# A change to a kernel

A Trainium2 kernel in raw Bass. Each change is traced through the code before it is run; then its result is given, and at the end why.

## The inputs

From the reference program:

~~~python
D_MODEL = 1024
BATCH = 1
SEQ = 2048
DEPTH = 1
GRID_W = 64
CTX_LEN = 256
ROPE_THETA = 10000.0
Q_BLOCK = 128
EPS = 1e-6
MLA_HEADS = 6
MLA_NOPE = 64
MLA_ROPE = 32
MLA_V = 64
MLA_Q_RANK = 256
MLA_KV_RANK = 128
GQA_HEADS = 6
GQA_KV_HEADS = 2
GQA_HEAD_DIM = 64
CONV_WIDTH = 256
D_FF = 4 * D_MODEL
MLA_OUT = MLA_HEADS * MLA_V
GQA_OUT = GQA_HEADS * GQA_HEAD_DIM
MIX_WIDTH = MLA_OUT + GQA_OUT + CONV_WIDTH
GQA_KV_W = GQA_KV_HEADS * GQA_HEAD_DIM
KV_COLS = MLA_KV_RANK + MLA_ROPE + 2 * GQA_KV_W
Q_COLS = MLA_Q_RANK + GQA_HEADS * GQA_HEAD_DIM
IN_COLS = KV_COLS + Q_COLS + 3 * CONV_WIDTH
ALPHA = (2.0 * DEPTH) ** 0.25
BETA = (8.0 * DEPTH) ** -0.25
N_MOD = 6
kernel_name = "hybrid_mla_gqa_shortconv_dit_trunk"
_drawn_inputs = setup_inputs
def setup_inputs(seed: int = 0) -> dict:
    key = jax.random.key(seed)
    ks = jax.random.split(key, 24)
    nrm = jax.random.normal
    f32 = jnp.float32
    d = D_MODEL
    return {
        "x": nrm(ks[0], (BATCH, SEQ, d), f32),
        "c": nrm(ks[1], (BATCH, d), f32),
        "ctx": nrm(ks[2], (BATCH, CTX_LEN, d), f32),
        "c_ctx": nrm(ks[3], (d,), f32),
        "w_ada": nrm(ks[4], (DEPTH, d, N_MOD * d), f32) * (0.5 * d ** -0.5),
        "b_ada": nrm(ks[5], (DEPTH, N_MOD * d), f32) * 0.01,
        "w_in": nrm(ks[6], (DEPTH, d, IN_COLS), f32) * d ** -0.5,
        "g_cq": 1.0 + 0.1 * nrm(ks[7], (DEPTH, MLA_Q_RANK), f32),
        "w_uq": nrm(ks[8], (DEPTH, MLA_Q_RANK, MLA_HEADS * (MLA_NOPE + MLA_ROPE)), f32) * MLA_Q_RANK ** -0.5,
        "g_ckv": 1.0 + 0.1 * nrm(ks[9], (DEPTH, MLA_KV_RANK), f32),
        "w_ukv": nrm(ks[10], (DEPTH, MLA_KV_RANK, MLA_HEADS * (MLA_NOPE + MLA_V)), f32) * MLA_KV_RANK ** -0.5,
        "g_qn": 1.0 + 0.1 * nrm(ks[11], (DEPTH, GQA_HEAD_DIM), f32),
        "g_kn": 1.0 + 0.1 * nrm(ks[12], (DEPTH, GQA_HEAD_DIM), f32),
        "w_conv": nrm(ks[13], (DEPTH, 3, CONV_WIDTH), f32) * 3.0 ** -0.5,
        "w_o": nrm(ks[14], (DEPTH, MIX_WIDTH, d), f32) * (BETA * MIX_WIDTH ** -0.5),
        "ln1_g": 1.0 + 0.1 * nrm(ks[15], (DEPTH, d), f32),
        "ln1_b": 0.02 * nrm(ks[16], (DEPTH, d), f32),
        "w_mlp1": nrm(ks[17], (DEPTH, d, D_FF), f32) * d ** -0.5,
        "w_mlp2": nrm(ks[18], (DEPTH, D_FF, d), f32) * (BETA * D_FF ** -0.5),
        "ln2_g": 1.0 + 0.1 * nrm(ks[19], (DEPTH, d), f32),
        "ln2_b": 0.02 * nrm(ks[20], (DEPTH, d), f32),
    }
def setup_inputs(seed=0):
    import zlib
    import numpy as np
    out = dict(_drawn_inputs(seed))
    spreads = {}
    factors = {'ctx': 8.0,
     'c_ctx': 8.0,
     'b_ada': 6.302,
     'g_cq': 8.0,
     'w_uq': 7.373,
     'g_ckv': 8.0,
     'g_qn': 8.0,
     'g_kn': 8.0,
     'ln1_b': 2.875,
     'ln2_b': 2.957}
    for name, (base, spread) in spreads.items():
        noise = np.random.default_rng([zlib.crc32(name.encode()), seed]).standard_normal(out[name].shape)
        drawn = base * np.exp(spread * noise) if base else spread * noise
        out[name] = __import__('jax').numpy.asarray(drawn.astype(out[name].dtype))
    for name, factor in factors.items():
        out[name] = (out[name] * factor).astype(out[name].dtype)
    return out
~~~

## The kernel

This version passes the check below. Parts that the changes do not touch are left out, as marked.

~~~python
from contextlib import ExitStack
import numpy as np
import concourse.bass as bass
from concourse import mybir
F32 = mybir.dt.float32
F32R = mybir.dt.float32r
ACT = mybir.ActivationFunctionType
ALU = mybir.AluOpType
AX = mybir.AxisListType
P = 128
D = 1024
T = 2048
# ... lines 13 to 17 left out
KT = KEYS // P
# ... lines 19 to 33 left out
QB = 512
NQB = T // QB
class Shared:
    pass
def need(eng, sem, value):
    if not isinstance(value, int) or value > 0:
        eng.wait_ge(sem, value)
# ... lines 41 to 43 left out
def stage_modulate(nc, g, a):
    with ExitStack() as ctx:
        sb = lambda n, s, d=F32: ctx.enter_context(nc.sbuf_tensor(n, s, d))
        sem = lambda n: early_semaphore(nc, g, n)
# ... lines 48 to 55 left out
        ps = ctx.enter_context(nc.psum_tensor("ada_ps", [P, 4, 512], F32))
# ... lines 57 to 95 left out
        def _(act):
# ... lines 97 to 99 left out
            nc.scalar.activation(g.minus_ident_r[:, :], g.ident[:, :], ACT.Copy, scale=-1.0).then_inc(e_done, 1)
            for k in range(KD):
                if k == BETWEEN:
                    act.wait_ge(w_used, KD)
                    nc.scalar.activation(row_sb[:, :], row_ps[:, :], ACT.Copy).then_inc(turn_step, 1)
                act.wait_ge(rows_in[k % ROWS], 16 * (k // ROWS + 1))
                nc.scalar.activation(g.w_hi[:, k], rows[k % ROWS], ACT.Copy).then_inc(w_hi_set, 1)
                if k == BETWEEN:
                    act.wait_ge(g.modulated, 1)
                    nc.scalar.activation(g.u_hi[:, :, :], g.xt[0][:, :, :], ACT.Copy).then_inc(g.uhi_set, 1)
# ... lines 110 to 165 left out
def stage_project(nc, g, a):
    with ExitStack() as ctx:
        mem = ctx.enter_context(ExitStack())
        sb = lambda n, s, d=F32: mem.enter_context(nc.sbuf_tensor(n, s, d))
        ps = lambda n, s: ctx.enter_context(nc.psum_tensor(n, s, F32))
        sem = lambda n: early_semaphore(nc, g, "p_" + n)
# ... lines 172 to 202 left out
        turned, hi_out, lo_out, stored = sem("turned"), sem("hi_out"), sem("lo_out"), sem("stored")
        v_set = sem("v_set")
# ... lines 205 to 209 left out
        STEPS_C, STEPS_X = 9, 11
# ... lines 211 to 216 left out
        def schedule(eng, split, work, out, in_halves=False, between=lambda: None, second_in=None):
# ... lines 218 to 241 left out
        def store_x(eng, n, done=stored, heads=True, conv=True):
            raw = lambda t: t.bitcast(F32)
            q = bass.ds((n - CT) * P, P)
            if heads:
                for part, (ta, tb) in enumerate(((a_hi, b_hi), (a_lo, b_lo))):
                    eng.dma_start(g.cq[part][:, :, q].rearrange("c p t -> p c t"), raw(ta[:, 1:3])).then_inc(done, 16)
                    eng.dma_start(g.qg[part][:, q].rearrange("(c p) t -> p c t", p=P), raw(tb[:, 1:4])).then_inc(done, 16)
# ... lines 249 to 251 left out
        def store_kv(eng, n, done=stored):
            raw = lambda t: t.bitcast(F32)
            tok = bass.ds(n * P, P)
            for part, (ta, tb, tk) in enumerate(((a_hi, b_hi, k_hi), (a_lo, b_lo, k_lo))):
                eng.dma_start(g.ckv[part][:, tok], raw(ta[:, 0])).then_inc(done, 16)
                eng.dma_start(g.kg[part][:, tok], raw(tb[:, 0])).then_inc(done, 16)
                eng.dma_start(g.kpe[part][:, tok], raw(tk[:, :])).then_inc(done, 16)
# ... lines 259 to 263 left out
        def _(sp):
# ... lines 265 to 273 left out
            def store(n, is_x):
                sp.wait_ge(hi_out, n + 1)
                sp.wait_ge(lo_out, n + 1)
                sp.wait_ge(v_set, n + 1)
# ... lines 278 to 291 left out
            for c in range(CT + TT - 3, CT + TT):
                if c == CT + TT - 2:
                    sp.wait_ge(ulo_set, CT + TT - 1)
                    for done, (at, w, _, _) in zip(w_up_in, EXPANSION):
                        sp.dma_start(at, w).then_inc(done, 16)
                step(0, c)
            sp.wait_ge(bank_done, banks_before(CT + TT))
            sp.wait_ge(stored, stores_before(CT + TT - 2))
# ... lines 300 to 304 left out
            for half, part in enumerate((slice(0, DH), slice(DH, P))):
                sp.dma_start(g.gq_first[part, :].bitcast(F32), g.qg[half][0:DH, 0:BLK]).then_inc(g.first_heads_in, 16)
# ... lines 307 to 310 left out
            sp.wait_ge(v_set, CT + TT)
            sp.wait_ge(stored, stores_before(CT + TT - 1))
        @block.scalar
        def _(act):
            def split(n, c, pair):
                act.wait_ge(modulated, n + 1)
                need(act, bank_done, banks_before(n - 1))
                nc.scalar.activation(u_hi[c % 2][:, :, :], xt[c % 2][:, :, :], ACT.Copy).then_inc(uhi_set, 1)
            def work(n, c, is_x):
                at, hs = banks_before(n), h[c % 2]
# ... lines 321 to 323 left out
                for b in range(banks):
                    act.wait_ge(bank_done, at + (b + 1))
                    c0, cn = BANKS[b]
                    nc.scalar.activation(hs[:, c0:c0 + cn], main[:, b, 0:cn], ACT.Copy).then_inc(bank_out, 1)
                act.wait_ge(bank_out, at + banks)
# ... lines 329 to 335 left out
            def out(n, c, is_x):
# ... lines 337 to 344 left out
                nc.scalar.activation(k_hi[:, :], tr_k[0:ROPE, 0:P], ACT.Copy).then_inc(hi_out, 1)
                nc.scalar.activation(v_st[:, :], h[c % 2][:, O_GV:O_GV + P], ACT.Copy).then_inc(v_set, 1)
            def between():
                for done, (at, _, hi, _) in zip(w_up_in, EXPANSION):
                    act.wait_ge(done, 16)
                    nc.scalar.activation(hi, at, ACT.Copy).then_inc(w_up_hi, 1)
# ... lines 351 to 353 left out
        def _(dve):
# ... lines 355 to 360 left out
            def work(n, c, is_x):
                if isinstance(n, int) and n == 0:
                    dve.wait_ge(tables_in, 48)
                at, seen = before(n, STEPS_C, STEPS_X), [0]
                def link(ins):
                    seen[0] += 1
                    ins.then_inc(step, 1)
                    dve.wait_ge(step, at + seen[0])
# ... lines 369 to 412 left out
            def between():
                for n, (at, _, hi, lo) in enumerate(EXPANSION):
                    dve.wait_ge(w_up_hi, n + 1)
                    nc.vector.tensor_tensor(lo, at, hi, ALU.subtract).then_inc(w_up_lo, 1)
# ... lines 417 to 494 left out
def open_expansion(nc, g):
# ... lines 496 to 498 left out
    g.raw = g.raw_rows[:, :, :].rearrange("p (q r) n -> p q (r n)", q=2).rearrange("p q (k f) -> p q k f", k=KD)
# ... lines 500 to 505 left out
    sb = lambda n, s, d=F32R: g.expansion.enter_context(nc.sbuf_tensor("e_" + n, s, d))
    g.gq_first = sb("gq_first", [P, BLK])
    g.ckv_hi, g.ckv_lo = sb("ckv_hi", [P, KEYS]), sb("ckv_lo", [P, KEYS])
    g.cq_hi, g.cq_lo = ([sb(f"cq_{part}{i}", [P, 2, QB]) for i in range(NQB)] for part in ("hi", "lo"))
    g.e_cs = [sb(f"cs{i}", [6 * 16, 2, QB], F32) for i in range(NQB)]
    sem = lambda n: g.expansion.enter_context(nc.semaphore("e_" + n))
    g.late_stored = sem("late_stored")
    g.first_heads_in = sem("first_heads_in")
    g.ckv_in = [sem(f"ckv_in{i}") for i in range(3)]
    g.cq_in, g.cs_in = [sem(f"cq_in{i}") for i in range(NQB)], [sem(f"cs_in{i}") for i in range(NQB)]
def load_ckv(eng, g, part, cols):
    for half, t in enumerate((g.ckv_hi, g.ckv_lo)):
        eng.dma_start(t[:, cols].bitcast(F32), g.ckv[half][:, cols]).then_inc(g.ckv_in[part], 16)
def load_cq(eng, g, b):
    for half, t in enumerate((g.cq_hi, g.cq_lo)):
        eng.dma_start(t[b][:, :, :].bitcast(F32), g.cq[half][:, :, b * QB:(b + 1) * QB].rearrange("c p t -> p c t")).then_inc(g.cq_in[b], 16)
def load_cs(eng, g, a, b):
    eng.dma_start(g.e_cs[b][:, :, :], a["cs_rope"][:, :, b * QB:(b + 1) * QB]).then_inc(g.cs_in[b], 16)
def stage_expand(nc, g, a):
    with ExitStack() as ctx:
        sb = lambda n, s, d=F32: ctx.enter_context(nc.sbuf_tensor("e_" + n, s, d))
        ps = lambda n, s: ctx.enter_context(nc.psum_tensor("e_" + n, s, F32))
        sem = lambda n: ctx.enter_context(nc.semaphore("e_" + n))
        ctx.enter_context(g.expansion)
        ckv_hi, ckv_lo, cq_hi, cq_lo, cs = g.ckv_hi, g.ckv_lo, g.cq_hi, g.cq_lo, g.e_cs
        uq_hi, uq_lo, ukv_hi, ukv_lo = g.uq_hi, g.uq_lo, g.ukv_hi, g.ukv_lo
        st_hi, st_lo = sb("st_hi", [P, 2, 3, QB], F32R), sb("st_lo", [P, 2, 3, QB], F32R)
        rt, ro = sb("rt", [6 * 16, 4, QB]), sb("ro", [6 * 16, 2, QB])
        ro_hi, ro_lo = sb("ro_hi", [6 * 16, 2, QB], F32R), sb("ro_lo", [6 * 16, 2, QB], F32R)
        VG = 6
        NVG = KT // VG
        v_out = sb("v_out", [P, 2, HM, VG, DH])
# ... lines 538 to 550 stand in the diff
        raw = lambda t: t.bitcast(F32)
        ITEMS = 6
        items_before = lambda b: b * ITEMS + 3
        ALONE = 10
        PLACES = [(0, "ring")] * ITEMS + [(0, "v")] * VG + [(1, "ring")] * ITEMS + [(1, "v")] * VG + [(2, "v")] * VG + [(3, "end")] * ALONE
# ... lines 556 to 562 stand in the diff
                sp.wait_ge(lo_set, items)
                for half, t in enumerate((st_hi, st_lo)):
                    sp.dma_start(dst[half][:, tok].rearrange("(c p) t -> p c t", p=P), raw(t[:, kind, :, 0:tok.stop - tok.start])).then_inc(st_stored[kind], 16)
            g.late_kv(sp)
            g.late_conv(sp)
            store_set(1, 3, g.kn, slice(0, CTX))
            sp.wait_ge(g.late_stored, 16 * LATE_STORES)
            load_ckv(sp, g, 2, slice(CTX + QB, KEYS))
# ... lines 571 to 595 stand in the diff
                act.wait_ge(tile_done, n + 1)
                need(act, st_stored[kind], 32 * former)
                nc.scalar.activation(st_hi[:, kind, c, 0:width], ring[:, c, 0:width], ACT.Copy).then_inc(hi_set, 1)
            def values(b, tiles):
                for t in tiles:
                    act.wait_ge(v_done, t + 1)
                    if b >= 2:
                        act.wait_ge(v_stored[b % 2], 16 * (b // 2))
                    nc.scalar.activation(v_out[:, b % 2, :, t % VG, :], v_ps[:, t % 2, 0:HM * DH].rearrange("p (h v) -> p h v", v=DH), ACT.Copy).then_inc(v_set, 1)
            for c in range(3):
                item(c, 1, c, 0, CTX)
# ... lines 607 to 618 stand in the diff
                pool.wait_ge(rope_mults, b + 1)
                need(pool, rope_lo, b)
                nc.gpsimd.tensor_tensor(ro[:, 0], rt[:, 0], rt[:, 1], ALU.subtract)
                nc.gpsimd.tensor_tensor(ro[:, 1], rt[:, 2], rt[:, 3], ALU.add).then_inc(rope_set, 1)
                pool.wait_ge(rope_hi, b + 1)
                need(pool, rope_stored, b * 32)
                nc.gpsimd.tensor_tensor(ro_lo[:, :, :], ro[:, :, :], ro_hi[:, :, :], ALU.subtract).then_inc(rope_lo, 1)
        @block.vector
        def _(dve):
            def item(n, kind, c, width=QB):
                dve.wait_ge(hi_set, n + 1)
                nc.vector.tensor_tensor(st_lo[:, kind, c, 0:width], ring[:, c, 0:width], st_hi[:, kind, c, 0:width], ALU.subtract).then_inc(lo_set, 1)
            def read_maxima(items):
                for c in items:
                    s, k = MAX_ITEMS[c]
                    dve.wait_ge(mx_done, c + 1)
                    nc.vector.reduce_max(g.mpart[0][:, s, k:k + 1], mx_bank(c)[:, 0:MAX_CHUNKS[k][1]], AX.X).then_inc(mx_read, 1)
# ... lines 636 to 644 stand in the diff
                need(dve, rope_set, b)
                dve.wait_ge(cs_in[b], 16)
                nc.vector.tensor_tensor(rt[:, 0], ev, cos, ALU.mult)
# ... lines 648 to 653 stand in the diff
                for n in range(VG):
                    read_maxima(maxima_at(b, "v", n))
            read_maxima(last_maxima)
        @block.tensor
        def _(pe):
            pe.wait_ge(ckv_in[0], 32)
            def products(out, parts):
                for q, (sh, sl, mh, ml) in enumerate(parts):
                    for m, (x, y) in enumerate(((sh, mh), (sh, ml), (sl, mh))):
                        mm = nc.tensor.matmul(out, x, y, start=(q == 0 and m == 0), stop=(q == len(parts) - 1 and m == 2))
                return mm
            def k_tile(n, c, col, width):
                need(pe, lo_set, n - 2)
                w, tok = slice(c * P, (c + 1) * P), slice(col, col + width)
                products(ring[:, c, 0:width], [(ukv_hi[:, w], ukv_lo[:, w], ckv_hi[:, tok], ckv_lo[:, tok])]).then_inc(tile_done, 1)
            def maxima(items):
                for c in items:
                    s, k = MAX_ITEMS[c]
# ... lines 672 to 680 stand in the diff
                k_tile(c, c, 0, CTX)
            def q_parts(b, c0):
# ... lines 683 to 695 stand in the diff
                    k_tile(items_before(b) + 3 + c, c, CTX + b * QB, QB)
                    maxima(maxima_at(b, "ring", 3 + c))
                for t in range(b * VG, (b + 1) * VG) if b < NVG else ():
                    need(pe, v_set, t - 1)
                    k = slice(t * P, (t + 1) * P)
                    products(v_ps[:, t % 2, 0:HM * DH], [(ckv_hi[:, k], ckv_lo[:, k], ukv_hi[:, 384:], ukv_lo[:, 384:])]).then_inc(v_done, 1)
                    maxima(maxima_at(b, "v", t % VG))
            maxima(last_maxima)
BLK = 2 * QB
MAX_CHUNKS = [(k, min(QB, KEYS - k)) for k in range(0, KEYS, QB)]
EARLY_KEYS = T
MAX_ITEMS = [(s, k) for late in range(2) for s in range(BLK // P) for k, (k0, width) in enumerate(MAX_CHUNKS) if late == (k0 + width > EARLY_KEYS)]
LOADS_REST, LOADS_FIRST = 7, 4
LOADS_G = LOADS_REST + 2
STRIPS = (slice(0, DH), slice(DH, P))
def load_keys(eng, g, h, done, keys=slice(0, KEYS)):
# ... lines 712 to 714 left out
def halves(rows, half):
    return rows.rearrange("p (b r n) -> p b r n", r=2, n=QB)[:, :, half, :]
def load_heads(eng, g, h, done):
    raw = lambda t: t.bitcast(F32)
    kv = h // (HG // HKV)
    rows, krows = slice(h * DH, (h + 1) * DH), slice(kv * DH, (kv + 1) * DH)
    for half, strip in enumerate(STRIPS):
        for part in range(2):
            eng.dma_start(raw(g.gq[strip, :, part, :]), halves(g.qg[part][rows], half)).then_inc(done, 16)
        eng.dma_start(raw(g.gk_ll[strip, :]), g.kg[1][krows]).then_inc(done, 16)
# ... lines 725 to 728 left out
def open_slots(nc, g):
# ... lines 730 to 742 left out
    sem = lambda n: g.ctx.enter_context(nc.semaphore("o_" + n))
# ... lines 744 to 751 left out
        for half in range(2):
# ... lines 753 to 756 left out
def stage_attend(nc, g, a):
    with ExitStack() as ctx:
# ... lines 759 to 761 left out
        ps = lambda n, s: ctx.enter_context(nc.psum_tensor("a_" + n, s, F32))
        sem = lambda n: ctx.enter_context(nc.semaphore("a_" + n))
        NBLK = T // BLK
        PER_HEAD = 2 * NBLK
        NSB = HM * PER_HEAD
        BATCH = 6
# ... lines 768 to 801 left out
        MXN = 3
# ... lines 803 to 812 left out
        def spots_of(b, kt):
# ... lines 814 to 816 left out
            for c in range(c0, c1):
                at = BATCH * ops * (c - c0) // max(c1 - c0 - 1, 1)
                step = min(at // ops, BATCH - 1)
                if batch * BATCH + step == kt:
                    spots.append((at - step * ops, c))
# ... lines 822 to 826 left out
        mem.close()
# ... lines 828 to 836 left out
        mx_done, mx_read, col_set, row_done, row_set = (sem(n) for n in ("mx_done", "mx_read", "col_set", "row_done", "row_set"))
# ... lines 838 to 844 left out
        ada_done, ada_set = sem("ada_done"), sem("ada_set")
        block = ctx.enter_context(nc.Block())
        raw = lambda t: t.bitcast(F32)
        SCALES = (float(QK) ** -0.5, float(DH) ** -0.5)
# ... lines 849 to 854 stand in the diff
            freed.extend(ends)
        banks(("row", 0), (row_set, rows_before(1)))
        for b in range(NSB):
            for kt in range(KT):
                for c in pairs_of(b, kt):
                    banks(("pair", c), *((mx_read, 2 * (c - NI) + n) for n in (1, 2)))
# ... lines 861 to 871 left out
        def bank(key, n=0):
            return mx[:, (bank_of[key] + n) % MXN, :]
        def bank_free(eng, key, n=0):
            former = bank_of[key] + n - MXN
            if former >= 0:
                eng.wait_ge(*freed[former])
        @block.sync
        def _(sp):
            for n in range(4):
                sp.dma_start(raw(rk_hh[ROPE * n:ROPE * (n + 1), :]), g.kpe[0]).then_inc(in_mh, 16)
            for strip in STRIPS:
                sp.dma_start(raw(rk_lm[strip.start:strip.start + ROPE, :]), g.kpe[1]).then_inc(in_ml, 16)
            def load_m(h):
                rows = slice(h * NOPE, (h + 1) * NOPE)
                def queries(strip, half, which, first, source, done):
                    for blk in range(NBLK):
                        at = blk * BLK + half * QB
                        to = slice(strip.start + first, strip.start + first + source.shape[0])
                        sp.dma_start(raw(mq[blk][to, which, :]), source[:, at:at + QB]).then_inc(done, 16)
                for half, strip in enumerate(STRIPS):
                    sp.dma_start(raw(nk_hh[strip, :]), g.kn[0][rows]).then_inc(in_mh, 16)
                    queries(strip, half, N_HI, 0, g.qn[0][rows], in_mh)
                    for part in range(2):
                        for r in range(2):
                            queries(strip, half, R_HL, ROPE * part + 16 * r, g.qr[part][r][h * 16:(h + 1) * 16], in_mh)
                for half, strip in enumerate(STRIPS):
                    sp.dma_start(raw(nk_ll[strip, :]), g.kn[1][rows]).then_inc(in_ml, 16)
                    queries(strip, half, N_LO, 0, g.qn[1][rows], in_ml)
                    for r in range(2):
                        queries(strip, half, R_HM, 16 * r, g.qr[0][r][h * 16:(h + 1) * 16], in_ml)
# ... lines 902 to 913 left out
            def store_part(n):
                c, q = PARTS[n]
                sp.wait_ge(cv_set, n + 1)
                for part, t in enumerate((c_hi, c_lo)):
                    tiles = slice(q * CQ // P, (q + 1) * CQ // P)
                    sp.dma_start(g.mix[part][tiles, :, 6 + c, :].rearrange("s p t -> p s t"), by_tile(raw(t[:, :]))).then_inc(cv_stored, 16)
            def store(b):
                h = head_of(b) + (0 if is_mla(b) else HM)
                row = slice((h % 2) * DH, (h % 2 + 1) * DH)
                sp.wait_ge(o_lo_set, b + 1)
                for part, t in enumerate((o_hi, o_lo)):
                    for half in range(2):
# ... lines 926 to 931 stand in the diff
            load_part(1)
            for b in range(NSB):
                i = head_of(b)
                if b % PER_HEAD == 0 and i:
# ... lines 936 to 952 left out
                if b == NSB - 2:
                    sp.wait_ge(ada_done, 2 * len(MOD_BLOCKS))
                    for k, row in enumerate(g.rows):
# ... lines 956 to 969 left out
            if kt in DVE_STEPS:
                return added_d, b * NDA + max(steps_of(b, DVE_STEPS, kt) - 1, 1)
            return added_p, b * NPA + max(steps_of(b, POOL_STEPS, kt) - 1, 1)
        @block.gpsimd
# ... lines 974 to 979 stand in the diff
                for tile, fill in [(rk_lm[rest, :], 1.0)] + [(mq[blk][rest, R_HM, :], 0.0) for blk in range(NBLK)]:
                    nc.gpsimd.memset(raw(tile), fill).then_inc(padded, 1)
                    pads += 1
                    pool.wait_ge(padded, pads)
# ... lines 984 to 987 left out
            def conv(n, k):
# ... lines 989 to 991 left out
                if k == 0:
                    need(pool, cv_set, n)
# ... lines 994 to 1036 left out
        def _(act):
            def row(b):
                act.wait_ge(row_done, b + 1)
                at = bank(("row", b))
                if not is_mla(b):
                    nc.scalar.activation(max_row[:, :], at, ACT.Copy).then_inc(row_set, 1)
                    return
                act.wait_ge(padded, PADS)
                for strip in STRIPS:
                    line = slice(strip.start + ROPE, strip.start + ROPE + 1)
                    nc.scalar.activation(mq[b % NBLK][line, R_HM, :], at[line, :], ACT.Copy).then_inc(row_set, 1)
            def copy_o(b):
                act.wait_ge(pv_done, NBATCH * (b + 1))
                need(act, nrm_set, b)
                nc.scalar.activation(o_sb[:, :], o_ps[:, :], ACT.Copy).then_inc(o_copied, 1)
            def high(b):
                act.wait_ge(nrm_set, b + 1)
                need(act, o_lo_set, b)
                need(act, o_stored, 64 * b)
                nc.scalar.activation(o_hi[:, :], o_nrm[:, :], ACT.Copy).then_inc(o_hi_set, 1)
            def weight_high(k):
                act.wait_ge(pv_done, NBATCH * (NSB - 2))
                act.wait_ge(cv_set, len(PARTS))
# ... lines 1060 to 1065 stand in the diff
                    act.wait_ge(scored, n + 1)
                    if n >= NPF:
                        act.wait_ge(pv_done, (n - NPF) // BATCH + 1)
                        act.wait_ge(*den_added(*divmod(n - NPF, KT)))
                    nc.scalar.activation(pf[n % NPF][:, :], sc[n % 2][:, :], ACT.Exp, scale=SCALES[0 if is_mla(b) else 1]).then_inc(exped, 1)
# ... lines 1071 to 1079 left out
        def _(dve):
            nc.vector.memset(raw(mcol), 0.0).then_inc(consts, 1)
            dve.wait_ge(consts, 1)
            def read_max(c):
# ... lines 1084 to 1086 left out
                for half in range(2):
                    dve.wait_ge(mx_done, 2 * (c - NI) + half + 1)
                    nc.vector.reduce_max(mpart[b % 2][:, s + 4 * half, k:k + 1], bank(("pair", c), half)[:, 0:CHUNKS[k][1]], AX.X).then_inc(mx_read, 1)
            def columns(b):
                need(dve, mx_read, 2 * NI * b)
                need(dve, row_done, b)
# ... lines 1093 to 1121 left out
            for b in range(NSB):
                for kt in range(KT):
# ... lines 1124 to 1131 left out
                    if b == W_BLOCK:
                        for k in W_GATED.get(kt, ()):
                            dve.wait_ge(gate_laid, 1)
                            dve.wait_ge(g.w_in[k % len(g.rows)], 16 * (k // len(g.rows) + 1))
                            for half in range(2):
                                part = g.rows[k % len(g.rows)][:, half * QB:(half + 1) * QB]
                                nc.vector.tensor_tensor(part, part, bank("gate", half), ALU.mult).then_inc(w_gated, 1)
# ... lines 1139 to 1147 left out
                    if b in MOD_BLOCKS and kt == ADA_COPY:
                        dve.wait_ge(ada_done, 2 * i + 1)
                        nc.vector.tensor_copy(ada_row[:, :], bank(("ada", b))).then_inc(ada_set, 1)
# ... lines 1151 to 1160 left out
        def _(pe):
            def pair(c):
# ... lines 1163 to 1170 left out
                at = mq[b % NBLK] if is_mla(b) else gq[:, b % NBLK]
# ... lines 1172 to 1180 left out
            def lay_row(b):
                pe.wait_ge(col_set, b + 1)
                bank_free(pe, ("row", b))
                at, first = bank(("row", b)), 0 if is_mla(b) else 32
# ... lines 1185 to 1219 left out
            def values(b, kt):
                n = b * KT + kt
                pe.wait_ge(exped, n + 1)
                if kt == 0:
                    need(pe, o_copied, b)
                    if is_mla(b) and b % NBLK == 0:
                        pe.wait_ge(in_mv, 16 * (head_of(b) + 1))
                for half in range(2):
                    mm = nc.tensor.matmul(o_ps[half * DH:(half + 1) * DH, :], v[0 if is_mla(b) else 1][:, kt], pf[n % NPF][:, half * QB:(half + 1) * QB],
# ... lines 1229 to 1231 left out
            def denominators(b):
                pe.wait_ge(added_p, NPA * (b + 1))
                bank_free(pe, ("den", b))
                for half in range(2):
                    mm = nc.tensor.matmul(bank(("den", b))[half * DH:(half + 1) * DH, :], g.ones[:, 0:DH], acc_p[b % 2][:, half * QB:(half + 1) * QB],
                                          start=True, stop=True, skip_group_check=True)
                mm.then_inc(den_done, 1)
            def modulations(i):
                pe.wait_ge(wa_in, 16 * (i + 1))
                bank_free(pe, ("ada", MOD_BLOCKS[i]))
                for k in range(KD):
                    mm = ada_strip(nc, g, bank(("ada", MOD_BLOCKS[i])), wa, k)
                mm.then_inc(ada_done, 1)
            def modulation_columns(i):
                pe.wait_ge(ada_set, 2 * i + 1)
                bank_free(pe, ("turn", MOD_BLOCKS[i]))
                for c in range(MT):
# ... lines 1249 to 1254 stand in the diff
                    scores(b, kt)
                    if i is not None and kt == ADA_TURN:
                        modulation_columns(i)
                    if b == W_BLOCK and kt == 0:
                        pe.wait_ge(ada_set, 4)
                        for half in range(2):
                            bank_free(pe, "gate", half)
                        gate_row(nc, pe, g, [bank("gate", half) for half in range(2)], 16).then_inc(gate_laid, 1)
# ... lines 1263 to 1272 left out
            pe.wait_ge(exped, NSB * KT)
            for k in range(KD):
                pe.wait_ge(g.w_lo_set, k + 1)
                mm = mix_row(nc, pe, g, g.y[0], 0, k)
# ... lines 1277 to 1282 stand in the diff
                              start=True, stop=True)
    return mm
ORDER = (3, 5, 2, 4, 1, 7, 6)
LEFT = {1: ("11", "22", 1), 2: ("21", "22", 1), 3: ("11", None, 0), 4: ("22", None, 0), 5: ("11", "12", 1), 6: ("21", "11", -1), 7: ("12", "22", -1)}
# ... lines 1287 to 1290 left out
SUMS = {side: [pos for pos, i in enumerate(ORDER) if table[i][1]] for side, table in (("left", LEFT), ("right", RIGHT))}
# ... lines 1292 to 1305 left out
def stage_mix(nc, g, a):
    with ExitStack() as ctx:
        sb = lambda n, s, d=F32: ctx.enter_context(nc.sbuf_tensor("o_" + n, s, d))
        ps = lambda n, s: ctx.enter_context(nc.psum_tensor("o_" + n, s, F32))
        sem = lambda n: ctx.enter_context(nc.semaphore("o_" + n))
        raw = lambda t: t.bitcast(F32)
# ... lines 1312 to 1351 left out
        def _(sp):
# ... lines 1353 to 1357 left out
            for q in range(2):
                sp.dma_start(g.raw[:, q], a["w1"][q]).then_inc(mlp_in, 16)
            def store_sums(p, poses):
                for pos in poses:
# ... lines 1362 to 1365 left out
                    for part, at in enumerate((ring_hi, ring_lo)):
                        sp.dma_start(g.uc[p // 4, pos, part][:, p % 4, :], raw(at[use % RING])).then_inc(uc_stored[use % RING], 16)
# ... lines 1368 to 1392 left out
        def _(act):
# ... lines 1394 to 1408 left out
            def highs(p):
                for pos, i in enumerate(ORDER):
# ... lines 1411 to 1418 left out
                    nc.scalar.activation(hi, first, ACT.Copy).then_inc(hi_set, 1)
# ... lines 1420 to 1430 left out
        def _(dve):
# ... lines 1432 to 1436 left out
            def work(s):
                seen, at = [0], r[s % 2]
# ... lines 1439 to 1447 left out
                nc.vector.scalar_tensor_tensor(out=at, in0=x[s % 2], scalar=ALPHA, in1=y[s % 2][:, :, :].rearrange("p b n -> p (b n)"), op0=ALU.mult, op1=ALU.add).then_inc(y_read, 1)
# ... lines 1449 to 1459 left out
                nc.vector.tensor_scalar(at, at, mv[:, 0:1], rstd[:, 0:1], ALU.subtract, ALU.mult).then_inc(normed, 1)
# ... lines 1461 to 1464 left out
                nc.vector.tensor_tensor(x1[s % 2], at, ln_g, ALU.mult).then_inc(scaled, 1)
# ... lines 1466 to 1513 left out
def stage_mlp(nc, g, a):
    g.banks.close()
    with ExitStack() as ctx:
        ps = lambda n, s: ctx.enter_context(nc.psum_tensor("f_" + n, s, F32))
        sem = lambda n: ctx.enter_context(nc.semaphore("f_" + n))
        raw = lambda t: t.bitcast(F32)
# ... lines 1520 to 1528 left out
        bank = ps("bank", [P, 8, 512])
# ... lines 1530 to 1579 left out
        def stored(eng, n):
# ... lines 1581 to 1590 left out
        def tail_done(eng, which):
            for e in which:
                eng.wait_ge(tail_stored[e], 32 * TAIL_SET.count(e))
        def uc_load(eng, j):
            hf, pos = divmod(j, NP)
            for part, t in enumerate((slot_hi, slot_lo)):
                eng.dma_start(raw(t[slot_of(j)]), g.uc[hf, pos, part]).then_inc(slot_in[slot_of(j)], 16)
# ... lines 1598 to 1639 left out
        def _(sp):
# ... lines 1641 to 1644 left out
            def tail_stores():
                for pos in range(NP):
                    sp.wait_ge(tail_lo_set, pos + 1)
                    for part, t in enumerate((tail_hi, tail_lo)):
                        sp.dma_start(g.uc[1, pos, part][:, 3, :], raw(t[pos])).then_inc(tail_stored[TAIL_SET[pos]], 16)
            def load_w1(n):
                sp.wait_ge(sum_set, sums_before(n - 2, SUMS["left"][-1]) + 1)
                sp.wait_ge(lo_set, NP * (n - 2) + ORDER.index(4) + 1)
                sp.dma_start(g.raw[:, n % 2], a["w1"][n % NQ]).then_inc(w1_in[n % 2], 16)
# ... lines 1654 to 1759 left out
        def _(act):
            def high(n, pos):
# ... lines 1762 to 1773 left out
                nc.scalar.activation(out, src, ACT.Copy).then_inc(hi_set, 1)
            def chunk_high(cc):
# ... lines 1776 to 1785 left out
                nc.scalar.activation(slot_hi[s][:, 0:2, :], x_raw[cc % XN], ACT.Copy).then_inc(chi, 1)
# ... lines 1787 to 1793 left out
                nc.scalar.activation(slot_hi[s][:, 2:4, :], y1[cc % YN], ACT.Copy).then_inc(chi, 1)
# ... lines 1795 to 1799 left out
            def begin(n, key, pos, sign):
# ... lines 1801 to 1806 left out
                nc.scalar.activation(h[n % 2][key], bank[:, (NP * n + pos) % 8, :], ACT.Copy, scale=sign).then_inc(a_set, 1)
# ... lines 1808 to 1820 left out
            def tail(n, pos):
# ... lines 1822 to 1829 left out
                nc.scalar.activation(by_tile(tail_hi[pos]), first, ACT.Copy).then_inc(tail_hi_set, 1)
# ... lines 1831 to 1865 left out
            nc.scalar.activation(gate.rearrange("p (b n) -> p b n", b=2), bank[:, 4:6, :], ACT.Copy).then_inc(gate_step, 1)
            def first(pr, tt):
                hf, i = PRODS[pr]
                for key, sign in ACT_FIRST[i]:
# ... lines 1870 to 1875 left out
                    nc.scalar.activation(quad(key, tt), bank[:, 4 * (pr % 2) + tt, :], ACT.Copy, scale=float(sign)).then_inc(first_set, 1)
# ... lines 1877 to 1888 left out
        def _(dve):
# ... lines 1890 to 1910 left out
            def add(n, key, pos, sign, k, begun):
# ... lines 1912 to 1915 left out
                nc.vector.tensor_tensor(t, t, bank[:, (NP * n + pos) % 8, :], plus(sign)).then_inc(c_set, 1)
# ... lines 1917 to 1967 left out
            def evacuate(pr, tt):
                hf, i = PRODS[pr]
                for n, (key, sign) in enumerate(DVE_ADDS[i]):
# ... lines 1971 to 1974 left out
                    nc.vector.tensor_tensor(out, out, bank[:, 4 * (pr % 2) + tt, :], plus(sign)).then_inc(add_set, 1)
# ... lines 1976 to 2033 left out
            def last():
                for tt in range(4):
# ... lines 2036 to 2038 left out
                    nc.vector.tensor_tensor(part, bank[:, 4 * (LAST % 2) + tt, :], gate[:, 0:512], ALU.mult).then_inc(last_mid, 1)
# ... lines 2040 to 2085 left out
        def _(pe):
# ... lines 2087 to 2106 left out
            gate_row(nc, pe, g, (bank[:, 4, :], bank[:, 5, :]), 40).then_inc(gate_step, 1)
# ... lines 2108 to 2162 left out
    two = lambda t: t.rearrange("p (k c) -> p k c", k=2)
# ... lines 2164 to 2172 left out
    g.qn, g.qr = dram("s_qn", [2, HM * NOPE, T]), dram("s_qr", [2, 2, HM * 16, T])
# ... lines 2174 to 2242 left out
~~~

## The check

Each version is built for the chip and then run in the instruction-level simulator with its race detector on. The run must end, and the outputs must be finite and agree with the reference within bounds. A version can fail by a data race, a semaphore race, a deadlock, NaN or inf, wrong values, a read of memory that it has not written, or a refusal by the build. The simulator fills memory that was never written with NaN and refuses most reads of bytes that still belong to an earlier tile.

## Change 1, to the kernel above

~~~diff
--- before.py
+++ after.py
@@ -538,13 +538,18 @@
         assert NVG < NQB and VG * P == CTX + QB
         ring, rope_ps, v_ps, mx_ps = ps("ring", [P, 3, QB]), ps("rope", [P, 2, QB]), ps("v", [P, 2, QB]), ps("mx", [P, QB])
         ckv_in, cq_in, cs_in = g.ckv_in, g.cq_in, g.cs_in
-        first_heads_in, heads_in = g.first_heads_in, sem("heads_in")
+        g.seam = ExitStack()
+        lasting = lambda n: g.seam.enter_context(nc.semaphore("e_" + n))
+        first_heads_in, heads_in = g.first_heads_in, lasting("heads_in")
         tile_done, hi_set, lo_set = sem("tile_done"), sem("hi_set"), sem("lo_set")
-        st_stored = [sem(f"st_stored{i}") for i in range(2)]
-        rope_done, rope_mults, rope_set, rope_hi, rope_lo, rope_stored = (sem(n) for n in (
-            "rope_done", "rope_mults", "rope_set", "rope_hi", "rope_lo", "rope_stored"))
+        st_stored, rope_stored = [lasting(f"st_stored{i}") for i in range(2)], lasting("rope_stored")
+        rope_done, rope_mults, rope_set, rope_hi, rope_lo = (sem(n) for n in (
+            "rope_done", "rope_mults", "rope_set", "rope_hi", "rope_lo"))
         v_done, v_set = sem("v_done"), sem("v_set")
-        v_stored = [sem(f"v_stored{i}") for i in range(2)]
+        v_stored = [lasting(f"v_stored{i}") for i in range(2)]
+        g.last_stores = [(st_stored[0], 32 * NQB), (st_stored[1], 32 * (NQB + 1)), (rope_stored, 32 * NQB)]
+        g.last_stores += [(v_stored[i], 16 * ((NVG + 1 - i) // 2)) for i in range(2)]
+        g.heads_in = heads_in
         mx_done, mx_read = sem("mx_done"), sem("mx_read")
         nc.clear_and_free_semaphores(g.early)
         block = ctx.enter_context(nc.Block())
@@ -556,7 +561,11 @@
         assert len(PLACES) == len(MAX_ITEMS)
         maxima_at = lambda b, where, n: [PLACES.index((b, where)) + n] if (b, where) in PLACES else []
         last_maxima = range(len(PLACES) - ALONE, len(PLACES))
-        mx_bank = lambda c: v_ps[:, c % 2, :] if c in last_maxima else mx_ps[:, :]
+        turning = [bank for b in range(NQB) for where, n in (("ring", ITEMS), ("v", VG), ("end", ALONE)) if (b, where) in PLACES
+                   for bank in ([0] * 3 + [1, 2, 0] if where == "ring" else [(1 + i) % 3 for i in range(n)])]
+        mx_bank = lambda c: mx_ps[:, :] if turning[c] == 0 else rope_ps[:, turning[c] - 1, :]
+        former = lambda c: max((n for n in range(c) if turning[n] == turning[c]), default=-1)
+        on_rope_before = lambda b: max((n for n, (at, _) in enumerate(PLACES) if at < b and turning[n]), default=-1)
         @block.sync
         def _(sp):
             def store_set(kind, items, dst, tok):
@@ -571,25 +580,19 @@
             load_keys(sp, g, 0, ckv_in[2], slice(EARLY_KEYS, KEYS))
             for b in range(NQB):
                 store_set(0, items_before(b) + 3, g.qn, slice(b * QB, (b + 1) * QB))
+                sp.wait_ge(rope_lo, b + 1)
+                for half, t in enumerate((ro_hi, ro_lo)):
+                    sp.dma_start(g.qr[half][:, :, b * QB:(b + 1) * QB].rearrange("s p t -> p s t"), raw(t[:, :, :])).then_inc(rope_stored, 16)
                 store_set(1, items_before(b) + 6, g.kn, slice(CTX + b * QB, CTX + (b + 1) * QB))
                 if b + 2 < NQB:
                     load_cq(sp, g, b + 2)
                     load_cs(sp, g, a, b + 2)
                 if b == 2:
                     load_heads(sp, g, 0, heads_in)
-                sp.wait_ge(rope_lo, b + 1)
-                for half, t in enumerate((ro_hi, ro_lo)):
-                    sp.dma_start(g.qr[half][:, :, b * QB:(b + 1) * QB].rearrange("s p t -> p s t"), raw(t[:, :, :])).then_inc(rope_stored, 16)
                 if b < NVG:
                     sp.wait_ge(v_set, VG * (b + 1))
                     sp.dma_start(g.vm[:, :, b * VG:(b + 1) * VG, :].rearrange("h p t v -> p h (t v)"),
                                  v_out[:, b % 2].rearrange("p h t v -> p h (t v)")).then_inc(v_stored[b % 2], 16)
-            sp.wait_ge(st_stored[0], 32 * NQB)
-            sp.wait_ge(st_stored[1], 32 * (NQB + 1))
-            sp.wait_ge(rope_stored, 32 * NQB)
-            for s in range(2):
-                sp.wait_ge(v_stored[s], 16 * ((NVG + 1 - s) // 2))
-            sp.wait_ge(heads_in, 16 * LOADS_REST)
         @block.scalar
         def _(act):
             def item(n, kind, c, former, width=QB):
@@ -607,12 +610,13 @@
             g.late_x(act)
             for b in range(NQB):
                 for c in range(ITEMS):
+                    if c == 3:
+                        act.wait_ge(rope_set, b + 1)
+                        need(act, rope_stored, 32 * b)
+                        nc.scalar.activation(ro_hi[:, :, :], ro[:, :, :], ACT.Copy).then_inc(rope_hi, 1)
                     item(items_before(b) + c, c // 3, c % 3, b + c // 3)
                 if b < NVG:
                     values(b, range(b * VG, (b + 1) * VG))
-                act.wait_ge(rope_set, b + 1)
-                need(act, rope_stored, b * 32)
-                nc.scalar.activation(ro_hi[:, :, :], ro[:, :, :], ACT.Copy).then_inc(rope_hi, 1)
         @block.gpsimd
         def _(pool):
             for b in range(NQB):
@@ -636,9 +640,6 @@
             for c in range(3):
                 item(c, 1, c, CTX)
             for b in range(NQB):
-                for c in range(3):
-                    item(items_before(b) + c, 0, c)
-                    read_maxima(maxima_at(b, "ring", c))
                 dve.wait_ge(rope_done, b + 1)
                 ev, od = rope_ps[0:96, 0, :], rope_ps[0:96, 1, :]
                 cos, sin = cs[b][:, 0, :], cs[b][:, 1, :]
@@ -648,6 +649,9 @@
                 nc.vector.tensor_tensor(rt[:, 1], od, sin, ALU.mult)
                 nc.vector.tensor_tensor(rt[:, 2], ev, sin, ALU.mult)
                 nc.vector.tensor_tensor(rt[:, 3], od, cos, ALU.mult).then_inc(rope_mults, 1)
+                for c in range(3):
+                    item(items_before(b) + c, 0, c)
+                    read_maxima(maxima_at(b, "ring", c))
                 for c in range(3):
                     item(items_before(b) + 3 + c, 1, c)
                     read_maxima(maxima_at(b, "ring", 3 + c))
@@ -672,9 +676,9 @@
                     k0, width = MAX_CHUNKS[k]
                     if c == 0:
                         pe.wait_ge(first_heads_in, 16 * LOADS_FIRST)
-                    if c == last_maxima[0]:
-                        pe.wait_ge(v_set, VG * NVG)
-                    need(pe, mx_read, c - 1 if c in last_maxima else c)
+                    if turning[c]:
+                        pe.wait_ge(rope_mults, PLACES[c][0] + 1)
+                    need(pe, mx_read, former(c) + 1)
                     nc.tensor.matmul(mx_bank(c)[:, 0:width], g.gq_first[:, s * P:(s + 1) * P], g.gk_hh[:, k0:k0 + width],
                                      start=True, stop=True).then_inc(mx_done, 1)
             for c in range(3):
@@ -683,13 +687,14 @@
                 return [(uq_hi[:, k, c0:c0 + P], uq_lo[:, k, c0:c0 + P], cq_hi[b][:, k], cq_lo[b][:, k]) for k in range(2)]
             for b in range(NQB):
                 pe.wait_ge(cq_in[b], 32)
+                need(pe, rope_mults, b)
+                need(pe, mx_read, on_rope_before(b) + 1)
+                products(rope_ps[:, 0, :], q_parts(b, 384))
+                products(rope_ps[:, 1, :], q_parts(b, 512)).then_inc(rope_done, 1)
                 for c in range(3):
                     pe.wait_ge(lo_set, items_before(b) + c - 2)
                     products(ring[:, c, :], q_parts(b, c * P)).then_inc(tile_done, 1)
                     maxima(maxima_at(b, "ring", c))
-                need(pe, rope_mults, b)
-                products(rope_ps[:, 0, :], q_parts(b, 384))
-                products(rope_ps[:, 1, :], q_parts(b, 512)).then_inc(rope_done, 1)
                 if b < 2:
                     pe.wait_ge(ckv_in[b + 1], 32 if b == 0 else 32 + 16 * len(STRIPS))
                 for c in range(3):
@@ -849,6 +854,9 @@
         LOADS_HI, LOADS_LO = 22, 14
         KPE_HI, KPE_LO = 4, 2
         rows_before = lambda b: sum(2 if is_mla(n) else 1 for n in range(b))
+        def stores_done(eng):
+            for stored, count in g.last_stores:
+                eng.wait_ge(stored, count)
         freed, bank_of = [], {}
         def banks(key, *ends):
             bank_of[key] = len(freed)
@@ -926,6 +934,7 @@
                         cols = cols_of(b, half)
                         tiles = slice(cols.start // P, cols.stop // P)
                         sp.dma_start(g.mix[part][tiles, row, h // 2, :].rearrange("s p t -> p s t"), by_tile(raw(t[half * DH:(half + 1) * DH, :]))).then_inc(o_stored, 16)
+            stores_done(sp)
             load_m(0)
             load_part(0)
             load_wa(0)
@@ -974,6 +983,7 @@
         def _(pool):
             nc.gpsimd.memset(cp[0][:, 0:1], 0.0).then_inc(cv_step, 1)
             pool.wait_ge(cv_step, 1)
+            stores_done(pool)
             pads = 0
             for strip in STRIPS:
                 rest = slice(strip.start + ROPE, strip.stop)
@@ -1060,6 +1070,7 @@
                 act.wait_ge(w_gated, 2 * (k + 1))
                 nc.scalar.activation(g.wo_hi[k], g.rows[k % len(g.rows)], ACT.Copy).then_inc(g.w_hi_set, 1)
             row(0)
+            stores_done(act)
             for b in range(NSB):
                 for kt in range(KT):
                     n = b * KT + kt
@@ -1249,6 +1260,7 @@
                     mm = nc.tensor.matmul(bank(("turn", MOD_BLOCKS[i]))[:, 2 * c:2 * c + 2], ada_row[:, c * P:(c + 1) * P], g.sel[:, :], start=True, stop=True)
                 mm.then_inc(ada_done, 1)
             lay_row(0)
+            pe.wait_ge(g.heads_in, 16 * LOADS_REST)
             for b in range(NSB):
                 i = MOD_BLOCKS.index(b) if b in MOD_BLOCKS else None
                 for kt in range(KT):
@@ -1277,6 +1289,7 @@
                 if k == DEN_AT:
                     denominators(NSB - 1)
             mm.then_inc(g.y_done, 1)
+    g.seam.close()
 def gate_row(nc, pe, g, ps_pair, m0):
     for k in range(KD):
         mm = nc.tensor.matmul(ps_pair[k // 4][:, (k % 4) * P:(k % 4 + 1) * P], g.mods[:, m0 + k, 0:1].to_broadcast([P, P]), g.ident[:, :],
~~~

### Trace

1. Hunks, in the diff's order.
 a. `stage_expand` semaphores: `heads_in`, `st_stored`, `rope_stored` and `v_stored` move to `g.seam`; `g.last_stores` and `g.heads_in` are new.
 b. Maxima banks: `turning`, `mx_bank`, `former`, `on_rope_before`; overflow maxima move from `v_ps` to the two `rope_ps` banks.
 c. SP: the `qr` store moves before the K store; the closing waits go.
 d. ACT: the `ro_hi` copy moves before item 3.
 e. DVE: the rope products move before the three Q items.
 f. PE `maxima`: new waits; the `v_set` wait goes.
 g. PE: the rope matmuls move to the head of block b.
 h. `stage_attend`: `stores_done` on SP, Pool and ACT; a `heads_in` wait on PE; `g.seam.close()` at the end.

2. Lengths. `PLACES` holds 6+6+6+6+6+10 = 40 entries. `MAX_ITEMS` is 8 strips times 5 chunks of 2304 keys (four of 512, one of 256) = 40. `turning` walks b = 0..3 in the order ring, v, end, as `PLACES` does, and gives 0,0,0,1,2,0 for a ring group, 1,2,0,1,2,0 for a v group, and 1,2,0,1,2,0,1,2,0,1 for the end: 40 values. Bank 0 is `mx_ps`; 1 and 2 index `rope_ps[:, 0]` and `rope_ps[:, 1]`, each 512 fp32, one bank. Legal for matmul and for a DVE read.

3. Can a maximum overwrite an unread one? PE runs `need(pe, mx_read, former(c) + 1)`.
 Item 0: former -1, no wait. Item 1: needs 1. Item 3 (bank 1): no former. Item 5 (bank 0): former 2, needs 3. Item 6 (bank 1): former 3, needs 4. Item 30 (bank 1): former 27, needs 28. Item 39 (bank 1): former 36, needs 37.
 DVE reads in item order, with one `mx_read` increment each, so former+1 includes the read of the former item. Closed.

4. Can a maximum overwrite rope results before DVE reads them? Item 3 lies in block 0 and waits `rope_mults` 1, which is attached to the last of the four products. A middle item, 18, is in block 1 and waits 2; item 30 in block 3 waits 4. The Trainium skill's PSUM page says to guard by bank with the increment on the producing instruction; here it sits on DVE's last read, and its ScalarE/VectorE queues are strict FIFO. Closed.

5. Can the next rope product overwrite a maximum? `on_rope_before(1)` is item 10, so `mx_read` 11; item 11 is in `mx_ps`. `on_rope_before(2)` is 22, so 23. For block 3 it is 28, so 29. For block 0 there is none. `need(pe, rope_mults, b)` also stands. Every rope-bank item of earlier blocks is covered.

6. Does the new order deadlock? Block 0: PE waits `cq_in[0]`, makes the rope products, increments `rope_done` to 1. DVE, having done the three context items, waits it with `cs_in[0]` and multiplies; `rope_mults` 1 releases Pool, whose `rope_set` 1 releases ACT before item 3. ACT's Q items 0..2 need only tiles from PE, which come after the rope matmuls on its queue. PE's item 1 waits `mx_read` 1, which DVE gives after Q item 0. PE item 3 waits `rope_mults` 1, which DVE gives before any Q item. No cycle.
 Block 1: PE's rope waits `mx_read` 11. DVE reads items 6..11 at the end of its block 0, after only `mx_done`. PE issued those maxima in block 0. Block 3: PE waits 29, read by DVE at the end of block 2. The ten end items are issued and read after both loops, in one order. Closed.

7. Buffers of the rope path. DVE writes `rt` for block b after `need(dve, rope_set, b)`, so Pool has read the former `rt`. Pool writes `ro` after `rope_lo` b, which follows `rope_hi` b, so ACT has read it. ACT writes `ro_hi` after `rope_stored` 32b and Pool writes `ro_lo` after the same. Pool's read of `ro_hi` for block b-1 ended before its `rope_lo` b, on which that store depended. SP stores after `rope_lo` b+1.
 Is `rope_stored` ambiguous? The DMAs of block b start only after `rope_lo` b+1, which follows both waits at 32b; only two DMAs can be counted towards each threshold. Closed.

8. SP's reorder. ACT's `st_hi` kind 0 waits `st_stored[0]` at 32b, kind 1 at 32(b+1), both supplied by earlier SP blocks. SP's `rope_lo` b+1 wait sits between the Q and K stores. It needs ACT's copy before item 3, not K items, so the K store's wait on `lo_set` is not needed for it. ACT's value copies still follow item 5. `load_cq` for b+2 comes after these waits but none of them needs it.

9. The removed final waits. Thresholds in `g.last_stores`: `st_stored[0]` 128, `st_stored[1]` 160, `rope_stored` 128, `v_stored[0]` 16*(4//2) = 32 (blocks 0 and 2), `v_stored[1]` 16 (block 1). All equal the totals issued. The semaphores outlive the stage in `g.seam`, which closes after the attention block, so none is released before its waits. Six semaphores are retained against the 256 per core named by the Trainium skill's overview page, of which some are reserved; the rest of the count is in left-out lines.

10. DRAM reads after the seam. SP's `load_m(0)` reads `g.kn`, `g.qn` and `g.qr`, and follows `stores_done(sp)`. Printed loads of these arrays are all on SP. Any hidden load on Pool or ACT after their `stores_done` is covered as well. PE's `heads_in` wait at 16*7 precedes every score and pair matmul in the loop, the first readers of `g.gq` and `g.gk_ll`; `lay_row(0)` before it reads column maxima.

11. SBUF reuse is the sharper question: `st_*`, `ro_*` and `v_out` are released while stores may still read them. About 24+8+18 KiB per partition are concerned. ACT's exponent writes to `pf` follow `stores_done(act)`. The Pool pads follow its own. DVE's denominator adds need exponents; convolution outputs need Pool.
 Three writes precede any such wait: Pool's `memset(cp[0][:, 0:1], 0.0)`, DVE's `memset(raw(mcol), 0.0)` with what `columns(0)` writes, and ACT's `row(0)`. Block 0's maxima come from `gq_first` and `gk_hh`, which points to a GQA block, so `row(0)` would write `max_row` without the `padded` wait.
 Do `cp`, `mcol`, `max_row` or the second `mpart` lie over the released staging tiles? Their allocation is in left-out lines. The released stage also holds `rt`, `ro` and some 70 KiB of `g.expansion` that no pending DMA reads, and the allocations of `open_slots` persist. The printed lines do not show an overlap; the possibility stays open.

12. Correction to step 10: `lay_row(0)` is unaffected by `heads_in`, but it does lead to the `max_row` write of step 11; its safety rests on placement alone.

13. Weighing. Bank rotation, rope ordering, semaphore totals and DRAM ordering all close. The riskiest new access within the stage, a maximum in `rope_ps`, closes by `pe.wait_ge(rope_mults, PLACES[c][0] + 1)` and `need(pe, mx_read, on_rope_before(b) + 1)`. The remaining possible fault is a race of the small early writes in attention with the last stores, dependent on unseen addresses. No certain fault is found, so the forecast is a pass, with a data race as the alternative.

Verdict before the run: it passes the check (chance of passing: 69 in 100).

### Result

The version failed with a data race.

~~~text
RaceCondition: Single-core race (core 0)
WRITE(a_rk_hh) without proper synchronization with prior op READ(e_st_hi) that updates e_st_stored0 to 112, but this WRITE only waited on e_st_stored0 >= 96. Both are SDMA packets (numbered per (queue, engine) ring, over the whole run, in the order their producers registered them): prior is packets on HWDGE queue of SP (qSPDynamicHW) engines 0,1,2,3,4,5,6,7,8,9,10,11,12,13,14,15 (#315 on engine 0); current is packets on HWDGE queue of SP (qSPDynamicHW) engines 0,1,2,3,4,5,6,7,8,9,10,11,12,13,14,15 (#321 on engine 0): the two DMAs spray these bytes over their engines differently (or the simulat [cut]
Prior Instruction I-1851 :  SP DMACopy wait:S[e_lo_set]>=24 out=[dt.float32@s_qn_set+1536:[[2048, 128], [262144, 3], [1, 512]]] in=[dt.float32@e_st_hi_set:[[3072, 128], [512, 3], [1, 512]]] queue=qSPDynamicHW mode=Copy oob_is_err=True cce_op=AluOpType.bypass single_packet=False ant_dge_precooked=True  update:S[e_st_stored0]+=16
Current Instruction I-2578 :  SP DMACopy out=[dt.float32@a_rk_hh_set:[[2304, 32], [1, 2304]]] in=[dt.float32@s_kpe_set:[[2304, 32], [1, 2304]]] queue=qSPDynamicHW mode=Copy oob_is_err=True cce_op=AluOpType.bypass single_packet=False ant_dge_precooked=True  update:S[a_in_mh]+=16
~~~

## Trying a fix

The message, cut near "(or the simulat", sets the block 3 Q store from `st_hi` (`lo_set` 24 = items_before(3) + 3, raising `st_stored[0]` to 112) against the first `g.kpe[0]` load into `rk_hh`. That load stands at the head of attention's SP body, before `stores_done(sp)`, whose threshold is 128. The 96 that it had waited for is 32*3, ACT's wait before block 3's Q items, reached through `lo_set`. Removing SP's closing waits exposed it; step 11 counted three early writes and missed the `rk_hh` and `rk_lm` loads. The waits must precede every SBUF write over the released staging. Moving them to the head of the SP body does that. The Pool memset, ACT's `row(0)` and DVE's `mcol` and column writes have the same gap; whether they overlap rests on left-out lines, so they get the same order.

~~~diff
--- before.py
+++ after.py
@@ -886,4 +886,5 @@
         @block.sync
         def _(sp):
+            stores_done(sp)
             for n in range(4):
                 sp.dma_start(raw(rk_hh[ROPE * n:ROPE * (n + 1), :]), g.kpe[0]).then_inc(in_mh, 16)
@@ -935,5 +936,4 @@
                         tiles = slice(cols.start // P, cols.stop // P)
                         sp.dma_start(g.mix[part][tiles, row, h // 2, :].rearrange("s p t -> p s t"), by_tile(raw(t[half * DH:(half + 1) * DH, :]))).then_inc(o_stored, 16)
-            stores_done(sp)
             load_m(0)
             load_part(0)
@@ -982,7 +982,7 @@
         @block.gpsimd
         def _(pool):
+            stores_done(pool)
             nc.gpsimd.memset(cp[0][:, 0:1], 0.0).then_inc(cv_step, 1)
             pool.wait_ge(cv_step, 1)
-            stores_done(pool)
             pads = 0
             for strip in STRIPS:
@@ -1070,6 +1070,6 @@
                 act.wait_ge(w_gated, 2 * (k + 1))
                 nc.scalar.activation(g.wo_hi[k], g.rows[k % len(g.rows)], ACT.Copy).then_inc(g.w_hi_set, 1)
+            stores_done(act)
             row(0)
-            stores_done(act)
             for b in range(NSB):
                 for kt in range(KT):
@@ -1090,4 +1090,5 @@
         @block.vector
         def _(dve):
+            stores_done(dve)
             nc.vector.memset(raw(mcol), 0.0).then_inc(consts, 1)
             dve.wait_ge(consts, 1)
~~~

Every SP load, and every SBUF write of Pool, ACT and DVE in attention, now follows the full store counts 128, 160, 128, 32 and 16. PE writes only PSUM and keeps its `heads_in` wait. All five counts come from stores issued in the previous stage, so the added waits cannot form a cycle. No semaphore or space is added. The remaining risk is a left-out reader of the head loads, or a fault in the reordered expansion that stayed hidden. Chance of passing: 87 in 100.

The patched version passed the check.

The run confirms that the patch clears the race; the patched version was not run on a chip. The SP hunks cure it. The hunks on Pool, ACT and DVE were not tested alone and guess at left-out addresses, so they may add more order than needed. They give up the overlap of DVE's `mcol` and column work, ACT's `row(0)` and Pool's first memset with the last stores; PE's `lay_row(0)` then waits too, through `col_set`.

## Why change 1 failed

Before the change, SP's closing `sp.wait_ge(st_stored[0], 32 * NQB)` put the `g.kpe[0]` load into `rk_hh` after the store that reads `st_hi`. The rule that decides is on the Trainium skill's DMA page: nothing orders DMAs across the 16 engines, and only the full completion count says that one is done. Within one ring a later write does follow an earlier read, but when a store and a load are spread differently over the engines, their packets for the same bytes can lie in different rings, even though both DMAs use all 16. A chip could store corrupted queries; the intervening work may hide it.

The trace in hindsight. Step 11 went wrong: "Three writes precede any such wait". Step 10 prepared the error by starting SP at `load_m(0)`, as if `stores_done(sp)` opened the queue. The body after `@block.sync` begins with `for n in range(4):` and its `sp.dma_start`, while the added wait comes after the nested definitions; reading that body from its first statement shows it. The trace did ask the right question, reuse of the staging tiles, and left it open. Step 13 carried the omission on: it named "a race of the small early writes" as the remaining possible fault, while the race lay in SP's loads.

Whether the early `cp`, `mcol` and `max_row` writes of steps 11 and 12 lie over the staging tiles stays open. The failed run named none of them, but it reports one race, and the patched version puts them all behind the waits.

The other figures recount correctly: 40 entries, `mx_read` 11, 23 and 29, totals 128, 160, 128, 32 and 16, and 24, 8 and 18 KiB. The decisions of steps 2 to 9 on the banks, the rope order and the totals hold.

To carry over. When completion waits move from the end of one stage into the next stage's queues, read each engine's body from its first top-level statement: any DMA or engine write into reused SBUF, and any load of what the old stores wrote, may be unordered with those stores if it is issued before the moved wait, a DMA even on the same queue.
